# A change to a kernel

A Trainium2 kernel in raw Bass. Each change is traced through the code before it is run; then its result is given, and at the end why.

## The inputs

From the reference program:

~~~python
D_MODEL = 1024
BATCH = 1
SEQ = 512
DEPTH = 1
HEAD_DIM = 64
ROPE_DIMS = HEAD_DIM // 4
ROPE_THETA = 500000.0
NORM_EPS = 1e-6
NEG_INF = -1e30
NSA_HEADS = 8
NSA_KV_GROUPS = 2
NSA_Q_PER_KV = NSA_HEADS // NSA_KV_GROUPS
CMP_BLOCK = 32
CMP_STRIDE = 16
CMP_HIDDEN = 256
SLC_BLOCK = 64
SLC_TOPN = 16
FORCE_SCORE = 1e3
WIN = 512
NSA_QBLOCK = 64
DIL_PATTERNS = ((128, 1), (512, 4), (2048, 16))
DIL_GROUPS = len(DIL_PATTERNS)
DIL_HEADS_PER_GROUP = 4
DIL_WIDTH = DIL_HEADS_PER_GROUP * HEAD_DIM
DIL_BLOCK = 128
NSA_Q_COLS = NSA_HEADS * HEAD_DIM
NSA_KV_COLS = NSA_KV_GROUPS * HEAD_DIM
NSA_GATE_COLS = 3 * NSA_HEADS
DIL_COLS = DIL_GROUPS * 3 * DIL_WIDTH
MERGE_COLS = 2 * D_MODEL
IN_COLS = NSA_Q_COLS + 6 * NSA_KV_COLS + NSA_GATE_COLS + DIL_COLS + MERGE_COLS
PEER_HEADS = 8
PEER_NKEYS = 128
PEER_TOPK = 16
PEER_QDIM = 128
PEER_N_EXPERTS = PEER_NKEYS ** 2
PEER_CHUNK = 128
DEPTH_2 = 2
POOL_WIDTH = 512
POOL_WINDOWS = (2, 4, 8, 16)
GLA_HEADS = 4
GLA_DK = 64
def setup_inputs(seed=0):
    out = dict(first_inputs(seed))
    for name, value in second_inputs(seed + 1).items():
        if name != "x":
            out[name + "_2"] = value
    return out
def setup_inputs(seed=0):
    import zlib
    import numpy as np
    out = dict(_drawn_inputs(seed))
    spreads = {}
    factors = {'nsa_q_norm': 3.524,
     'nsa_k_norm': 4.257,
     'dil_q_norm': 3.908,
     'dil_k_norm': 4.141,
     'norm_post_ffn_2': 3.421,
     'pool_scale_2': 9.674,
     'gla_norm_2': 15.795,
     'mla_q_norm_2': 8.0,
     'mla_kv_norm_2': 8.0}
    for name, (base, spread) in spreads.items():
        noise = np.random.default_rng([zlib.crc32(name.encode()), seed]).standard_normal(out[name].shape)
        drawn = base * np.exp(spread * noise) if base else spread * noise
        out[name] = __import__('jax').numpy.asarray(drawn.astype(out[name].dtype))
    for name, factor in factors.items():
        out[name] = (out[name] * factor).astype(out[name].dtype)
    return out
~~~

## The kernel

This version passes the check below. Parts that the changes do not touch are left out, as marked.

~~~python
# ... lines 1 to 4 stand in the diff
F32 = mybir.dt.float32
F32R = mybir.dt.float32r
I32 = mybir.dt.int32
BF16 = mybir.dt.bfloat16
U32 = mybir.dt.uint32
ACT = mybir.ActivationFunctionType
ALU = mybir.AluOpType
AX_X = mybir.AxisListType.X
# ... lines 13 to 21 left out
N_CMP, CMP_ROWS = 31, 32
CMP_BLOCK, CMP_STRIDE, CMP_HIDDEN = 32, 16, 256
KEYS, TOPK, HEADS = 128, 16, 8
Z_Q, Z_KS, Z_KW, Z_DIL, Z_KC, Z_VC, Z_CHUNKS = 0, 4, 5, 6, 18, 19, 20
LAYERS = 2
# ... lines 27 to 33 left out
DIRECT, DENSE = P, SEQ - P
EG = 8
WT = 32
WTT = DENSE // WT
# ... lines 38 to 47 left out
AT_OUT, AT_QUERIES, E0 = AT_UP + DC, AT_UP + 2 * DC, AT_UP + 3 * DC
V0 = E0 + KEYS
# ... lines 50 to 71 stand in the diff
        self.nc, self.stacks = nc, []
    @contextmanager
    def scope(self):
        with ExitStack() as stack:
            self.stacks.append(stack)
            yield
            self.stacks.pop()
    def sb(self, name, shape, dt=F32):
        return self.stacks[-1].enter_context(self.nc.sbuf_tensor(name, shape, dt))
class Steps:
    def __init__(self, eng, sem):
        self.eng, self.sem, self.base, self.n = eng, sem, 0, 0
# ... lines 84 to 95 left out
class Pair:
    def __init__(self, products, masks, parts, weights, extra, values, dst):
        self.products, self.masks, self.parts, self.weights = products, masks, parts, weights
        self.extra, self.values, self.dst = extra, values, dst
def paired_attention(nc, name, C, pairs, scale, cols, places, beside, by_scalar, lead):
    N, SIDES, WIDE, RING = len(pairs), 2, 4 * P, 3
    K, extra = len(pairs[0].parts), int(pairs[0].extra is not None)
    chunks = [extra + -(-len(p.values) // 2) for p in pairs]
    before = [sum(chunks[:n]) for n in range(N + 1)]
    scores, mixed, turned = places
    with Stage(nc, name) as st:
        probs = [st.sb(f"probs{j}", [P, SIDES, cols]) for j in range(2)]
        probs_t = [st.sb(f"probs_t{j}", [P, WIDE]) for j in range(RING)]
        weighted = pairs[0].weights is not None
# ... lines 110 to 120 left out
            return copied_v, before[n] - n * by_scalar + c - by_scalar + 1
        def shape_of(n, c):
# ... lines 123 to 129 stand in the diff
            @block.gpsimd
            def _(pool):
                beside.gpsimd(pool)
            @block.tensor
            def _(pe):
                def score(n):
                    if n >= 1:
                        pe.wait_ge(exp_done, SIDES * n)
                    for bank, q, keys, width in pairs[n].products:
                        for u in range(SIDES):
                            nc.tensor.matmul(scores[:, u, bank:bank + width], q[u], keys[u], start=True, stop=False)
                        for after, at, mask in pairs[n].masks:
                            if after == bank:
                                for u in range(SIDES):
                                    mm = nc.tensor.matmul(scores[:, u, at:at + mask.shape[1]], C.mask_ident, mask, start=False, stop=True)
                    mm.then_inc(scored, 1)
                def turn(n, c):
# ... lines 147 to 149 left out
                    if c < extra:
                        of = pairs[n].extra[0]
                        mm = nc.tensor.transpose(turned[g % 2][0:of.shape[1], 0:P], of, C.ident[:, :])
# ... lines 153 to 159 left out
                def mix(n, c):
# ... lines 161 to 164 left out
                    if c < extra:
                        v = pairs[n].extra[1]
                        mm = nc.tensor.matmul(mixed, v, probs_t[g % RING][0:v.shape[0], 0:P], start=True, stop=False)
# ... lines 168 to 196 left out
            def _(dve):
                V = nc.vector
                steps = Steps(dve, dve_steps)
                def largest(n):
# ... lines 201 to 204 left out
                    for u in range(SIDES):
                        of = scores[:, u, :].rearrange("p (k c) -> p k c", k=K)[:, :, 0:width]
# ... lines 207 to 276 left out
class CompressedWeights:
    HALVES, FIRST = 2, (0, 4)
    def __init__(self, nc, ident, z, k_both, masks, keep, gates, scale, bank, to):
        self.nc, self.ident, self.z, self.k_both, self.masks, self.keep = nc, ident, z, k_both, masks, keep
        self.gates, self.scale, self.bank, self.to = gates, scale, bank, to
# ... lines 282 to 306 left out
    def vector(self, dve, n):
# ... lines 308 to 311 left out
        if n in (1, 5):
# ... lines 313 to 319 left out
            V.tensor_tensor(self.shifted[:, :, :], of, self.top[:, :].unsqueeze(2).to_broadcast(wide), ALU.subtract).then_inc(self.shift_done, 1)
# ... lines 321 to 335 left out
    def scalar(self, act, n):
        if n in (1, 5):
            act.wait_ge(self.shift_done, n // 4 + 1)
            of = self.shifted[:, :, :]
            self.nc.scalar.activation(of, of, ACT.Exp, scale=self.scale).then_inc(self.exp_done, 1)
    def gpsimd(self, pool):
        for h in range(self.HALVES):
# ... lines 343 to 345 left out
            for j in range(2):
                of, to = (x[:, 8 * j:8 * j + 8, :].rearrange("p (t u) c -> p t u c", u=2) for x in (self.shifted, self.kept))
                keep = self.keep.rearrange("p (t c) -> p t c", t=TT).unsqueeze(2).to_broadcast([P, TT, 2, N_CMP])
                self.nc.gpsimd.tensor_tensor(to, of, keep, ALU.mult).then_inc(self.keep_done, 1)
class Stream:
    RAW, RING, AHEAD, LOADS = 4, 3, 2, 7
    def __init__(self, nc, st, pieces):
        self.nc, self.pieces = nc, pieces
        self.raw = [st.sb(f"raw{s}", [P, D], side="right") for s in range(self.RAW)]
        self.hi = [st.sb(f"hi{s}", [P, D], F32R, side="right") for s in range(self.RING)]
        self.lo = [st.sb(f"lo{s}", [P, D], F32R, side="right") for s in range(self.RING)]
        self.arrived = [st.sem(f"arrived{s}") for s in range(self.RAW)]
        self.hi_done, self.lo_done, self.used = st.sem("hi_done"), st.sem("lo_done"), st.sem("used")
# ... lines 359 to 385 left out
class Hidden:
    PLACES = 4
    def __init__(self, nc, st, chunks, h_hi, h_lo, a_dram):
        self.nc, self.chunks, self.h_hi, self.h_lo, self.ps, self.a_dram = nc, chunks, h_hi, h_lo, None, a_dram
        self.gelu = [st.sb(f"gelu{s}", [P, DENSE]) for s in range(self.PLACES)]
        self.gelu_done = st.sem("gelu_done")
        self.stored = [st.sem(f"stored{s}") for s in range(self.PLACES)]
# ... lines 393 to 403 left out
    def activate(self, act, n):
        act.wait_ge(self.chunks.used, E0 + n + 1)
# ... lines 406 to 409 left out
    def store(self, sp, n):
        sp.wait_ge(self.gelu_done, n + 1)
        sp.dma_start(self.a_dram[n], self.gelu[n % self.PLACES][:, :]).then_inc(self.stored[n % self.PLACES], 16)
CHOICE_STEPS = 72
AHEAD, LOADS = Stream.AHEAD, Stream.LOADS
class Pace:
    def __init__(self, dve, chunks, every, first, end):
        self.dve, self.chunks, self.every, self.next, self.end, self.spent = dve, chunks, every, first, end, 0.0
# ... lines 418 to 427 left out
class Direct:
    RING = 6
    SLOTS = HEADS * TOPK
    def __init__(self, nc, st, u_rows, v_rows):
        self.nc, self.u_rows, self.v_rows = nc, u_rows, v_rows
        self.rows = [st.sb(f"rows{s}", [P, D]) for s in range(self.RING)]
        self.tokens = st.sb("tokens", [P, D])
        self.sums = []
        self.at, self.share = st.sb("slot_at", [P, self.SLOTS], U32), st.sb("slot_share", [P, self.SLOTS])
        self.dots = st.sb("slot_dots", [P, self.SLOTS])
        self.landed = [st.sem(f"landed{s}") for s in range(self.RING)]
        self.named, self.row_done, self.gelu_done, self.weight_done, self.summed = (
            st.sem(f"slot_{x}") for x in ("named", "row_done", "gelu_done", "weight_done", "summed"))
# ... lines 441 to 459 left out
        n, V, to, weight = self.SLOTS + j, self.nc.vector, self.sums[j % 2][:, :], self.dots[:, j:j + 1]
# ... lines 461 to 474 left out
def expert_choice(nc, name, C, q, keys_sb, keys_in, chosen, chunks, hidden, direct, ps, ps_t):
# ... lines 476 to 479 left out
    with Stage(nc, name) as st:
# ... lines 481 to 493 left out
        scored, copied, sc_free, exp_ready, exp_done, found_done, turn_done, turn_free, dve_steps = (
            st.sem(x) for x in ("scored", "copied", "sc_free", "exp_ready", "exp_done",
# ... lines 496 to 502 stand in the diff
                for n in range(CHOICE_STEPS - 1):
                    hidden.store(sp, n)
                    chunks.load(sp, E0 + n + LOADS)
            @block.tensor
            def _(pe):
                def score(t):
                    if t >= 1:
                        pe.wait_ge(copied, t)
                    for side in range(2):
                        rows = slice(64 * side, 64 * side + 64)
                        for h in range(HEADS):
                            mm = nc.tensor.matmul(ps[:, side * HEADS + h, :], q[rows, h, t * P:(t + 1) * P],
# ... lines 515 to 561 left out
            def _(dve):
# ... lines 563 to 588 left out
                def sums(first, last, width):
                    shape = [P, HEADS, last - first, width]
# ... lines 591 to 651 left out
class Weighing:
    A_RAW, W_RING = 4, 2
    def __init__(self, st, built, w_dram, a_dram, hidden):
        self.w_dram, self.a_dram, self.hidden = w_dram, a_dram, hidden
        place = built[:, :, :, :].rearrange("p b e t -> p (b e t)")
        width = WTT * EG * WT
        self.wgt = [place[:, s * width:(s + 1) * width].rearrange("p (t m) -> p t m", t=WTT) for s in range(self.W_RING)]
        rest = self.W_RING * width
        self.a_raw = [place[:, rest + s * DENSE:rest + (s + 1) * DENSE] for s in range(self.A_RAW)]
        self.a_in = [st.sem(f"a_in{s}") for s in range(self.A_RAW)]
        self.w_in = [st.sem(f"w_in{s}") for s in range(self.W_RING)]
        self.prod_done = st.sem("prod_done")
    def place_a(self, b):
        return self.a_raw[b % self.A_RAW] if b >= self.A_RAW else self.first[b][:, 0:DENSE]
    def load_a(self, sp, b):
# ... lines 667 to 669 left out
        sp.dma_start(self.place_a(b), self.a_dram[b]).then_inc(self.a_in[b % self.A_RAW], 16)
# ... lines 671 to 681 left out
def expert_tables_and_outputs(nc, name, x, C, C2, chosen, w_dram, chunks, hidden, direct, ps, built, weighing, positions, constants):
    QUAD, TABLES, BUILT = 4, 3, 2
    N, PLACES = DENSE // QUAD, 6
# ... lines 685 to 687 left out
    RING, A_RAW, A_AHEAD, W_RING = chunks.RING, weighing.A_RAW, weighing.A_RAW + 2, weighing.W_RING
    LATE = Direct.SLOTS - DOTS_EARLY
    ROWS, ROWS_OVER = LATE + Direct.SLOTS, KEYS - 6
    with Stage(nc, name) as st:
# ... lines 692 to 702 left out
        angles = Angles(nc, st, C2, positions, constants)
        weighing.first = [angles.angle, angles.turns, *angles.left]
# ... lines 705 to 714 left out
        gelu_at = next(b for b in range(KEYS) if LATE in rows(b))
        def place(quad):
# ... lines 717 to 720 left out
        def wait_home(eng, quad):
# ... lines 722 to 728 stand in the diff
                act.wait_ge(minus_done, 1)
# ... lines 730 to 740 left out
                def take(quad):
                    wait_home(act, quad)
                    act.wait_ge(mm_done, quad + 1)
                    nc.scalar.activation(home(quad), place(quad).rearrange("p t e -> p e t"), ACT.Copy).then_inc(taken_s, 1)
                def high_a(b):
                    act.wait_ge(prod_done, b + 1)
                    if b >= RING:
                        act.wait_ge(chunks.used, V0 + b - RING + 1)
                    nc.scalar.activation(a_hi[b % RING][:, :], prod[b % 2][:, :], ACT.Copy).then_inc(a_hi_done, 1)
                for n in range(first, last):
                    hidden.activate(act, n - 1)
                    chunks.high(act, E0 + n + AHEAD)
# ... lines 753 to 760 left out
                for b in range(KEYS):
                    chunks.high(act, V0 + b + AHEAD)
# ... lines 763 to 773 left out
            def _(dve):
# ... lines 775 to 783 left out
                def take(quad):
                    wait_home(dve, quad)
                    dve.wait_ge(mm_done, quad + 1)
                    V.tensor_copy(home(quad), place(quad).rearrange("p t e -> p e t")).then_inc(taken_v, 1)
# ... lines 788 to 834 left out
            def _(pe):
# ... lines 836 to 847 left out
                for b in range(KEYS):
# ... lines 849 to 860 left out
                    mm.then_inc(chunks.used, 1)
# ... lines 862 to 866 left out
            def _(sp):
                angles.load(sp)
                for n in range(first, last):
                    hidden.store(sp, n - 1)
                    chunks.load(sp, E0 + n - 1 + LOADS)
                    for quad in quads(n - 2):
                        if quad % TILE == TILE - 1:
# ... lines 874 to 876 left out
                            sp.dma_start(w_dram[tt], flat(built[:, tt % BUILT, :, :])).then_inc(stored[tt % BUILT], 16)
# ... lines 878 to 891 left out
class Angles:
    def __init__(self, nc, st, C, positions, constants):
        self.nc, self.C, self.positions, self.rows = nc, C, positions, slice(MLA_ROPE0, MLA_QK)
        self.constants, self.constants_in = constants, st.sem("constants_in")
        self.pos_i = st.sb("pos_i", [P, SEQ], I32)
        self.angle = st.sb("angle", [P, SEQ])
        self.turns = st.sb("turns", [P, SEQ])
        self.left = [st.sb(f"left{j}", [P, SEQ]) for j in range(2)]
        self.pos_in, self.reduced, self.angle_steps = (st.sem(x) for x in ("pos_in", "reduced", "angle_steps"))
    def load(self, sp):
        n = MLA_QK - MLA_ROPE0
        for to, of in self.constants:
            sp.dma_start(to, of).then_inc(self.constants_in, 16)
        sp.dma_start(self.pos_i[self.rows, :], self.positions.partition_broadcast(n)).then_inc(self.pos_in, 16)
    def begin(self, dve):
        V, rows, C = self.nc.vector, self.rows, self.C
# ... lines 908 to 914 left out
    def reduce(self, dve, j):
# ... lines 916 to 922 left out
        angle, turns, left = self.angle[rows, :], self.turns[rows, :], self.left[j][rows, :]
# ... lines 924 to 926 left out
        steps.after(V.scalar_tensor_tensor(out=left, in0=turns, scalar=-c1, in1=angle, op0=ALU.mult, op1=ALU.add))
# ... lines 928 to 933 left out
        to = (self.C.sin2, self.C.cos2)[j]
        self.nc.scalar.activation(to[self.rows, :], self.left[j][self.rows, :], ACT.Sin)
class Gates:
    PLACES = 4
    def __init__(self, nc, stream, at, x_hi, x_lo, x_rstd, bank, m, gate_dram, stored, taken):
        self.nc, self.stream, self.at, self.x_hi, self.x_lo, self.x_rstd = nc, stream, at, x_hi, x_lo, x_rstd
        self.bank, self.m, self.gate_dram, self.stored, self.taken = bank, m, gate_dram, stored, taken
# ... lines 941 to 944 left out
    def store(self, sp, c):
        sp.wait_ge(self.taken, c + 1)
        s = c % self.PLACES
        sp.dma_start(self.gate_dram[c], self.m[:, s, :]).then_inc(self.stored[s], 16)
# ... lines 949 to 970 left out
class GatesByUnit:
    def __init__(self, gates, slots, left=None):
        self.gates, self.slots, self.left = gates, slots, left
# ... lines 974 to 999 left out
class GatesByPair(GatesByUnit):
    def vector(self, dve, n):
        if n in self.slots:
            self.gates.stream.low(dve, self.gates.at(self.slots[n]) + 2)
        if n == 0 and self.left is not None:
# ... lines 1005 to 1008 left out
def pool_and_gla(nc, name, C, y, values, w_a2, w_pool, scale, m, head_root, bank, gates):
# ... lines 1010 to 1015 left out
    with Stage(nc, name) as st:
# ... lines 1017 to 1029 left out
        (w_in, wp_in, ones_done, low_done, gates_mm, size_done, log_done, cum_mm, exp_done, dec_done, turn_mm, end_done,
         att_mm, att_done, kv_mm, state_done, out_mm, out_taken, squared, summed, rooted, diff_done, pool_mm, pool_taken,
         act_steps, dve_steps) = (
            st.sem(x) for x in ("w_in", "wp_in", "ones_done", "low_done", "gates_mm", "size_done", "log_done", "cum_mm",
                                "exp_done", "dec_done", "turn_mm", "end_done", "att_mm", "att_done", "kv_mm",
# ... lines 1035 to 1041 stand in the diff
                sp.dma_start(wp_sb[:, :, :], w_pool).then_inc(wp_in, 16)
                for c in range(9):
# ... lines 1044 to 1251 left out
def latent_products(nc, name, C, gains, y, head_rstd, m, v, q, k, bank, stream, at, gates):
    rows, all_rows, nope = slice(MLA_ROPE0, MLA_QK), slice(0, MLA_QK), slice(0, MLA_ROPE0)
    N = MLA_HEADS + 1
# ... lines 1255 to 1258 left out
    with Stage(nc, name) as st:
# ... lines 1260 to 1263 left out
        (hi_done, lo_done, tok_mm, tok_done, inverted, mm_done, taken, spread, normed, silu_done, turn_done, sin_done,
# ... lines 1265 to 1271 stand in the diff
                for n in (at_uk, at_uk + 1, at_uv):
# ... lines 1273 to 1430 left out
class Packed:
    def __init__(self, tile, layout):
        self.tile, self.at, col = tile, {}, 0
        for name, width in layout:
            self.at[name] = (col, col + width)
            col += width
# ... lines 1437 to 1441 left out
    return sum(w for _, w in layout)
# ... lines 1443 to 1498 left out
def lay_chunks(w, cols=None):
    if cols is not None:
        w = np.concatenate([w, np.zeros((w.shape[0], 1), w.dtype)], 1)[:, cols]
    K, N = w.shape
# ... lines 1503 to 1505 left out
def layout(x):
# ... lines 1507 to 1560 left out
    side_by_side = lambda w, n: w.reshape(-1, n, P, w.shape[2]).transpose(0, 2, 1, 3).reshape(-1, P, n * w.shape[2])
# ... lines 1562 to 1564 left out
    a["l_up"] = all_of(lambda n: np.stack([lay_chunks(x[of][n]).reshape(DC // 2, 2, P, 4 * P) for of in ("w_a_2", "w_b_2", "w_c_2")],
                                          1).transpose(0, 1, 3, 2, 4).reshape(BRANCHES * DC // 2, P, D))
    for to, of in (("l_wo", "w_o_2"), ("l_down", "w_ffn_down_2")):
        a[to] = all_of(lambda n, of=of: lay_chunks(x[of][n]))
    a["l_gu"] = all_of(lambda n: lay_chunks(x["w_ffn_gu_2"][n], gu_cols))
    return a
def norm_tiles(gains):
    out = [(Z_Q + n, gains["q"]) for n in range(4)] + [(Z_KS, gains["k1"]), (Z_KW, gains["k2"])]
    for g in range(3):
        out += [(Z_DIL + 4 * g + n, (gains["dq"] if n < 2 else gains["dk"])[:, g:g + 1]) for n in range(4)]
# ... lines 1575 to 1583 left out
def project_first(nc, name, A, C, consts, x, gains, h_hi, h_lo, x_rstd, z, gate_rows, head_rstd, tok, stream, bank):
    BANKS = 4
    with Stage(nc, name) as st:
        zsq = [st.sb(f"zsq{j}", [P, SEQ]) for j in range(2)]
        x_in = [st.sem(f"x_in{k}") for k in range(DC)]
        res = Residual(nc, st, C, x, gains["norm1"], h_hi, h_lo, x_rstd, z[:, 10:18, :], None, False, x_in)
        total, toks, heads = bank[4], bank[5][:, 0:2 * TT], bank[6]
        gains_in, shared_in, const_in, masks_in, taken, tok_mm, zsquared, hsummed, rooted = (
# ... lines 1592 to 1598 stand in the diff
                    sp.dma_start(x[:, k, :], A["x_t"][:, k, :]).then_inc(x_in[k], 16)
# ... lines 1600 to 1620 left out
            def _(pe):
# ... lines 1622 to 1629 left out
                for n in range(2, N_FIRST):
                    if n == 5:
                        pe.wait_ge(res.rstd_done, 1)
                        for t, at in enumerate(slices(TT) + [slice(r, SEQ, 4) for r in range(4)]):
                            mm = nc.tensor.matmul(toks[:, t:t + 1], x_rstd[:, at], C.ident[:, 0:1], start=True, stop=True)
# ... lines 1635 to 1672 left out
            def _(dve):
                def take(n):
                    dve.wait_ge(stream.used, n + 1)
                    if n == G_AT:
                        nc.vector.tensor_tensor(gate_rows, bank[n % BANKS][0:24, :], x_rstd[0:24, :], ALU.mult).then_inc(taken, 1)
                        return
                    nc.vector.tensor_tensor(z[:, chunk_at(n), :], bank[n % BANKS], x_rstd, ALU.mult).then_inc(taken, 1)
# ... lines 1680 to 1693 left out
def rope_and_compress(nc, name, A, C, gains, h_hi, h_lo, z, gate_rows, head_rstd, tok, v_tok, v4_tok, gates, k_cmp, v_cmp,
                      k_both, stream, bank, places):
    PER, BLOCKS, PAIRS = SEQ // CMP_STRIDE, 2 * (SEQ // CMP_STRIDE) - 1, CMP_STRIDE // 2
    tiles = norm_tiles(gains)
# ... lines 1698 to 1700 left out
    with Stage(nc, name) as st:
# ... lines 1702 to 1724 left out
        crossed = (crossed0, crossed1)
        N = len(tiles)
# ... lines 1727 to 1733 stand in the diff
                    sp.dma_start(cross[c][64:P, :], source[c][0:64, :]).then_inc(crossed[c], 16)
                    sp.dma_start(cross[c][0:64, :], source[c][64:P, :]).then_inc(crossed[c], 16)
# ... lines 1736 to 1738 left out
                for n in range(N):
                    if piece_at(n) is not None:
                        stream.load(sp, piece_at(n) - 1 + LOADS)
            @block.tensor
            def _(pe):
                mmul = nc.tensor.matmul
                def spread_heads(n):
# ... lines 1746 to 1748 left out
                    of = pick[n % 2][0:2 * N, :]
                    mmul(spread, of, r_hi[0:2 * N, :], start=True, stop=False)
                    mmul(spread, of, r_lo[0:2 * N, :], start=False, stop=True).then_inc(spread_done, 1)
# ... lines 1752 to 1828 left out
            def _(act):
                S = nc.scalar
                def take_values(to, of):
                    for t in range(TT):
                        S.activation(to[:, t, :], bank[t], ACT.Copy, scale=tok[:, of + t:of + t + 1]).then_inc(v_taken, 1)
# ... lines 1834 to 1887 left out
            def _(dve):
                V = nc.vector
                steps = Steps(dve, c_steps)
                def pair(c):
# ... lines 1892 to 1895 left out
                    for half in range(2):
                        rows = slice(64 * half, 64 * half + 64)
                        for g in range(2):
                            of = (source[c] if g == half else cross[c])[rows, :].rearrange("p (b j h) -> p b j h", j=PAIRS, h=2)
# ... lines 1900 to 1972 left out
    C, view = Constants(), Packed(shared, SHARED)
    C.ident, C.ones, C.iota, C.eps = (view[n] for n in ("ident", "ones", "iota", "eps"))
    view = Packed(const1, CONST1)
    C.heads, C.turn, C.cos, C.sin, C.two_rows = (view[n] for n in ("heads", "turn", "cos", "sin", "two_rows"))
    C.mask_ident = masks["ident"]
    return C
def attention_part(nc, A, x, C, stream, consts, gains, view, masks, gate_dram, gate_stored, gate_taken, y_nsa, y_dil):
    mem = Memory(nc)
    sb = mem.sb
    with mem.scope(), nc.psum_tensor("first_ps", [P, 8 * 512], F32) as ps:
# ... lines 1983 to 1986 left out
        h_hi, h_lo, x_rstd = sb("h1_hi", [P, DC, SEQ], F32R), sb("h1_lo", [P, DC, SEQ], F32R), sb("x1_rstd", [P, SEQ])
# ... lines 1988 to 1996 left out
        merge_gates = Gates(nc, stream, lambda c: AT_MERGE_GATES + c, h_hi, h_lo, x_rstd[:, :], bank[7:8], ring, gate_dram,
# ... lines 1998 to 2000 left out
        dilated(nc, C, masks, z, v_tok, v4_tok, [slice(r, SEQ, 4) for r in range(4)], y_dil, ps, beside)
        pairs, halves = [], (slice(0, 64), slice(64, P))
        for n in range(NSA_PAIRS):
            for t in range(TT):
                w, at = (t + 1) * P, slice(t * P, (t + 1) * P)
                q = [z[rows, Z_Q + n, at] for rows in halves]
                pairs.append(Pair(
                    products=[(512 * j, q, [z[rows, of, 0:w] for rows in halves], w) for j, of in enumerate((Z_KS, Z_KW))],
# ... lines 2009 to 2015 left out
def up_and_out(nc, name, C, stream, y_nsa, y_dil, x, gains, h_hi, h_lo, x_rstd, gate_dram, gate_stored):
    PLACES = 4
    with Stage(nc, name) as st:
# ... lines 2019 to 2024 left out
        ps = st.ps("ps", [P, 8 * 512])
# ... lines 2026 to 2031 left out
                                "hi_done", "squared", "summed", "low_done"))
# ... lines 2033 to 2039 stand in the diff
                    if c >= PLACES:
                        sp.wait_ge(taken, 2 * (c - PLACES) + 2)
                    for j in range(2):
                        sp.dma_start(gate[place(c, j)][:, :], gate_dram[DC * j + c]).then_inc(gate_here[place(c, j)], 16)
# ... lines 2044 to 2081 left out
            def _(act):
# ... lines 2083 to 2095 left out
                for d in range(DC):
# ... lines 2097 to 2100 left out
                    nc.scalar.activation(h_hi[:, d, :], x[:, d, :], ACT.Copy, scale=gains["norm2"][:, d:d + 1]).then_inc(hi_done, 1)
# ... lines 2102 to 2105 left out
                nc.scalar.activation(x_rstd, x_total, ACT.Sqrt, bias=C.eps[:, 0:1], scale=1.0 / D)
            @block.vector
            def _(dve):
# ... lines 2109 to 2115 left out
                def next_low(d):
                    dve.wait_ge(hi_done, d + 1)
                    V.scalar_tensor_tensor(out=h_lo[:, d, :], in0=x[:, d, :], scalar=gains["norm2"][:, d:d + 1],
                                           in1=h_hi[:, d, :].bitcast(F32), op0=ALU.mult, op1=ALU.subtract).then_inc(low_done, 1)
                for c in range(DC):
# ... lines 2121 to 2125 left out
                    V.tensor_tensor(total[c % 2][:, :], bank[2 * (c % 2)], gate[place(c, 0)][:, :], ALU.mult).then_inc(taken, 1)
                    V.tensor_tensor(term[c % 2][:, :], bank[2 * (c % 2) + 1], gate[place(c, 1)][:, :], ALU.mult).then_inc(taken, 1)
# ... lines 2128 to 2137 left out
def queries(nc, name, C, stream, x, gain, h_hi, h_lo, x_rstd, n_hi, n_lo, q, direct, load_keys):
    BANKS, PLACES = 4, 3
    with Stage(nc, name) as st:
        normed = [st.sb(f"normed{j}", [P, SEQ]) for j in range(PLACES)]
        ps = st.ps("ps", [P, BANKS * 512 + D])
        bank = [ps[:, at] for at in slices(BANKS, 512)]
# ... lines 2144 to 2150 stand in the diff
                for n in range(DC):
                    stream.load(sp, AT_QUERIES + n - 1 + LOADS)
# ... lines 2153 to 2173 left out
            def _(dve):
# ... lines 2175 to 2178 left out
                V.reciprocal(x_rstd, x_rstd).then_inc(inverted, 1)
                dve.wait_ge(inverted, 1)
                for n in range(DC):
# ... lines 2182 to 2184 left out
                    V.scalar_tensor_tensor(out=normed[n % PLACES][:, :], in0=x[:, n, :], scalar=gain[:, n:n + 1], in1=x_rstd,
                                           op0=ALU.mult, op1=ALU.mult).then_inc(norm_done, 1)
                    stream.low(dve, AT_QUERIES + n + 2)
                    if n >= 1:
                        low(n - 1)
# ... lines 2190 to 2202 stand in the diff
            hidden = Hidden(nc, st, chunks, h_hi, h_lo, a_dram)
            direct = Direct(nc, st, A["u_rows"], A["v"])
            with nc.sbuf_tensor("chosen", [P, 3, DENSE], F32) as chosen:
                with nc.sbuf_tensor("peer_q", [P, DC, SEQ], F32) as q:
                    queries(nc, "queries", C, chunks, x, gains["norm2"], next_hi, next_lo, x_rstd, h_hi, h_lo, q, direct, load_keys)
                    place.close()
                    ps = st.ps("ps", [P, 8 * 512])
                    bank = [ps[:, 512 * j:512 * j + 512] for j in range(8)]
                    hidden.ps = [bank[j][:, 0:DENSE] for j in range(2)]
                    expert_choice(nc, "choice", C, q, keys_sb, keys_in, chosen, chunks, hidden, direct,
                                  ps[:, 1024:3072].rearrange("p (h k) -> p h k", k=KEYS), bank[6])
                built = late.enter_context(nc.sbuf_tensor("built", [P, 2, KEYS, WT], F32, side="right"))
                weighing = Weighing(st, built, w_dram, a_dram, hidden)
                expert_tables_and_outputs(nc, "mix", x, C, C2, chosen, w_dram, chunks, hidden, direct, bank, built, weighing,
                                          A["positions"], constants2)
# ... lines 2218 to 2221 left out
def idle_products(nc, C, out, n):
    of = C.mask_ident.unsqueeze(1).to_broadcast([P, 4, P])
    for _ in range(n):
        nc.tensor.matmul(out.rearrange("p (a c) -> p a c", a=4), C.mask_ident, of, start=True, stop=True)
def slices(n, width=P):
    return [slice(k * width, (k + 1) * width) for k in range(n)]
class Residual:
    def __init__(self, nc, st, C, x, gain, hi, lo, rstd, m, m_rstd, adds, x_in=None):
        self.nc, self.C, self.x, self.gain, self.hi, self.lo = nc, C, x, gain, hi, lo
        self.rstd, self.m, self.m_rstd, self.adds, self.x_in = rstd, m, m_rstd, adds, x_in
        self.scaled, self.added, self.hi_done, self.lo_done, self.squared, self.summed, self.rooted, self.rstd_done = (
            st.sem(f"x_{x}") for x in ("scaled", "added", "hi_done", "lo_done", "squared", "summed", "rooted", "rstd_done"))
# ... lines 2234 to 2257 left out
        self.nc.scalar.activation(self.rstd, ps, ACT.Sqrt, bias=self.C.eps[:, 0:1], scale=1.0 / D).then_inc(self.rooted, 1)
# ... lines 2259 to 2271 left out
class Leaving:
    def __init__(self, nc, st, C, m, gain, rstd, acc):
        self.nc, self.C, self.m, self.gain, self.rstd, self.acc = nc, C, m, gain, rstd, acc
        self.sq, self.root_of_one = st.sb("m_sq", [P, SEQ]), st.sb("root_of_one", [P, 1])
        self.kept, self.squared, self.added, self.summed, self.rooted = (
            st.sem(f"m_{x}") for x in ("kept", "squared", "added", "summed", "rooted"))
# ... lines 2278 to 2288 left out
        before = self.sq_of(0) if d == 1 else self.acc
# ... lines 2290 to 2303 left out
        self.nc.scalar.activation(self.rstd, ps, ACT.Sqrt, bias=self.C.eps[:, 0:1], scale=1.0 / D).then_inc(self.rooted, 1)
# ... lines 2305 to 2332 left out
def project(nc, name, C, residual_of, stream, first, y, v_gla, bank):
    BANKS = 4
    with Stage(nc, name) as st:
# ... lines 2336 to 2339 left out
        def chunk_at(n):
# ... lines 2341 to 2347 stand in the diff
                    stream.load(sp, first + n - 1 + LOADS)
# ... lines 2349 to 2425 left out
def merge_and_out(nc, name, C, stream, first, y, wide_hi, wide_lo, m, rstd, x_rstd, gain, gate_dram, gate_stored):
# ... lines 2427 to 2429 left out
    with Stage(nc, name) as st:
        y_hi, y_lo = st.sb("y_hi", [P, 12, SEQ], F32R), st.sb("y_lo", [P, 12, SEQ], F32R)
        leave = Leaving(nc, st, C, m, gain, rstd, x_rstd)
        ps = st.ps("ps", [P, 8 * 512])
# ... lines 2434 to 2438 left out
        def term(n):
# ... lines 2440 to 2446 stand in the diff
                    for o in range(2):
# ... lines 2448 to 2450 left out
                        sp.dma_start(y[:, gate_at[s], :], gate_dram[DC * j + 2 * pair + o]).then_inc(gate_here[s], 16)
# ... lines 2452 to 2558 left out
def ffn(nc, name, C, residual_of, stream, first, m, m_rstd, gain):
    BANKS = 6
    with Stage(nc, name) as st:
# ... lines 2562 to 2564 left out
        ps = st.ps("ps", [P, 8 * 512])
# ... lines 2566 to 2570 left out
            return m[:, i % 2, :]
        def up_of(i):
# ... lines 2573 to 2579 stand in the diff
                    stream.load(sp, first + n - 1 + LOADS)
            @block.tensor
# ... lines 2582 to 2675 left out
                            leave.add(dve, d)
                leave.invert(dve)
# ... lines 2678 to 2684 stand in the diff
                    nc.vector.tensor_tensor(m[:, k, :], m[:, k, :], m_rstd, ALU.mult).then_inc(scaled, 1)
                scale(0)
# ... lines 2687 to 2697 left out
def second_constants(const, masks):
    view = Packed(const, CONST2)
    C = Constants()
    C.ident, C.ones, C.eps, C.cum, C.rev, C.same = (view[n] for n in ("ident", "ones", "eps", "cum", "rev", "same"))
    C.turn2, C.inv_freq, C.quarter = view["turn2"], view["inv_freq"], view["quarter"]
# ... lines 2703 to 2716 stand in the diff
def one_layer(nc, st, A, x, C, gains, gate_dram, stream, m, m_rstd, x_rstd, l):
    mem = Memory(nc)
    sb = mem.sb
# ... lines 2720 to 2725 left out
    def wide(name):
        return (nc.sbuf_tensor(f"{name}_hi{l}", [P, DC, SEQ], F32R, side="right"),
                nc.sbuf_tensor(f"{name}_lo{l}", [P, DC, SEQ], F32R, side="right"))
    def residual(gain, hi, lo, adds):
        return lambda st: Residual(nc, st, C, x, gains[gain], hi, lo, x_rstd, m, m_rstd, adds)
    with ExitStack() as rest:
        with mem.scope():
            y = sb(f"y{l}", [P, Y_CHUNKS, SEQ])
            with mem.scope():
                v = sb(f"v{l}", [P, TT, SEQ])
                hi_of, lo_of = wide("h3")
                with hi_of as h_hi, lo_of as h_lo, nc.psum_tensor(f"mid_ps{l}", [P, 8 * 512], F32) as ps:
                    bank = [ps[:, cols] for cols in slices(8, 512)]
                    project(nc, f"proj{l}", C, residual("pre_mix", h_hi, h_lo, l > 0), stream, first, y, v, bank)
                    gates = Gates(nc, stream, lambda c: at_mid + MID_ORDER.index(("gate", c)), h_hi, h_lo, x_rstd, bank[0:2], m,
                                  gate_dram, gate_stored, gate_taken)
                    pool_and_gla(nc, f"gla{l}", C, y, v, A["l_a2"][l], A["l_pool"][l], gains["pool"], m, m_rstd, bank, gates)
                    with mem.scope():
                        q, k = sb(f"q2{l}", [P, MLA_HEADS, SEQ]), sb(f"k2{l}", [P, MLA_HEADS, SEQ])
                        latent_products(nc, f"latent{l}", C, gains, y, m_rstd, m, v, q, k, bank, stream, at, gates)
# ... lines 2746 to 2748 left out
            h_hi, h_lo = (rest.enter_context(t) for t in wide("h4"))
            merge_and_out(nc, f"merge{l}", C, stream, at_merge, y, h_hi, h_lo, m, m_rstd, x_rstd, gains["post_mix"],
                          gate_dram, gate_stored)
        ffn(nc, f"ffn{l}", C, residual("pre_ffn", h_hi, h_lo, True), stream, at_merge + N_MERGE, m, m_rstd,
            gains["post_ffn"])
GATE_PAIRS = (0, 1, 2, 3, 5, 7, 9, 11, 13, 14, 15)
def latent_attention(nc, name, C, y, q, k, v, places, beside):
    pairs = []
    for i in range(MLA_HEADS // 2):
        for t, at in enumerate(slices(TT)):
            w = (t + 1) * P
            pairs.append(Pair(
# ... lines 2761 to 2764 left out
def program(nc, A, out):
    w_dram = nc.dram_tensor("expert_weights", [WTT, P, KEYS * WT], F32, kind="Internal").ap()
# ... lines 2767 to 2777 stand in the diff
                shared, gains1_sb = sb("shared_sb", [P, width_of(SHARED)]), sb("gains1_sb", [P, width_of(GAINS1)])
                gains1 = Packed(gains1_sb, GAINS1)
                with mem.scope():
                    y_nsa, y_dil = sb("y_nsa", [P, 4, SEQ]), sb("y_dil", [P, 2, SEQ])
                    gate_stored = [st.sem(f"gate_stored{s}") for s in range(Gates.PLACES)]
                    with mem.scope():
# ... lines 2784 to 2790 left out
                    const2 = st.sb("const2", [P, width_of(CONST2)], side="right")
                    gains2 = st.sb("gains2", [P, LAYERS, width_of(GAINS2)], side="right")
                    masks2 = st.sb("masks2", [P, width_of(MASKS2)], BF16, side="right")
                    C2 = second_constants(const2, Packed(masks2, MASKS2))
                    C2.cos2, C2.sin2 = (st.sb(n, [P, SEQ], side="right") for n in ("cos2", "sin2"))
                    place.enter_context(nc.sbuf_tensor("next_place", [P, 56], F32, side="right"))
                    next_hi, next_lo = (place.enter_context(nc.sbuf_tensor(n, [P, DC, SEQ], F32R, side="right"))
                                        for n in ("next_hi", "next_lo"))
                    x_rstd = place.enter_context(nc.sbuf_tensor("x2_rstd", [P, SEQ], F32, side="right"))[:, :]
# ... lines 2800 to 2807 stand in the diff
    nc = bacc.Bacc("TRN2", target_bir_lowering=False, num_devices=1)
    arrays = layout({n: np.asarray(v) for n, v in inputs.items()})
    A = {n: nc.dram_tensor(n, a.shape, mybir.dt.from_np(a.dtype), kind="ExternalInput").ap() for n, a in arrays.items()}
# ... lines 2811 to 2814 left out
~~~

## The check

Each version is built for the chip and then run in the instruction-level simulator with its race detector on. The run must end, and the outputs must be finite and agree with the reference within bounds. A version can fail by a data race, a semaphore race, a deadlock, NaN or inf, wrong values, a read of memory that it has not written, or a refusal by the build. The simulator fills memory that was never written with NaN and refuses most reads of bytes that still belong to an earlier tile.

## Change 1, to the kernel above

~~~diff
--- before.py
+++ after.py
@@ -1,4 +1,5 @@
 from contextlib import ExitStack, contextmanager
+import itertools
 import numpy as np
 import concourse.bass as bass
 from concourse import mybir
@@ -50,22 +51,42 @@
 def flat(ap):
     return ap.rearrange("p a b -> p (a b)")
 class Stage:
+    turns = itertools.count()
     def __init__(self, nc, name):
         self.nc, self.name, self.sems, self.stack = nc, name, [], ExitStack()
+        self.end = next(self.turns) % 2
     def __enter__(self):
         self.stack.__enter__()
         return self
     def sem(self, name):
-        self.sems.append(self.nc.alloc_semaphore(f"{self.name}_{name}"))
+        of = self.nc.free_semaphores
+        self.sems.append(self.nc.alloc_semaphore(f"{self.name}_{name}", num=max(of) if self.end else min(of)))
+        return self.sems[-1]
+    def sb(self, name, shape, dt=F32, side=None):
+        return self.stack.enter_context(self.nc.sbuf_tensor(f"{self.name}_{name}", shape, dt, side=side))
+    def ps(self, name, shape):
+        return self.stack.enter_context(self.nc.psum_tensor(f"{self.name}_{name}", shape, F32))
+    def block(self):
+        return self.nc.Block(no_gpsimd_drain=True)
+    def __exit__(self, *what):
+        if what[0] is None:
+            self.nc.clear_and_free_semaphores(self.sems)
+        return self.stack.__exit__(*what)
+class Around:
+    def __init__(self, nc, name, sems):
+        self.nc, self.name, self.sems, self.stack = nc, name, sems, ExitStack()
+    def __enter__(self):
+        self.stack.__enter__()
+        return self
+    def sem(self, name):
+        of = sorted(self.nc.free_semaphores)
+        self.sems.append(self.nc.alloc_semaphore(f"{self.name}_{name}", num=of[len(of) // 2]))
         return self.sems[-1]
     def sb(self, name, shape, dt=F32, side=None):
         return self.stack.enter_context(self.nc.sbuf_tensor(f"{self.name}_{name}", shape, dt, side=side))
     def ps(self, name, shape):
         return self.stack.enter_context(self.nc.psum_tensor(f"{self.name}_{name}", shape, F32))
     def __exit__(self, *what):
-        if what[0] is None:
-            self.nc.clear_and_free_semaphores(self.sems)
-            self.nc.all_engine_barrier()
         return self.stack.__exit__(*what)
 class Memory:
     def __init__(self, nc):
@@ -123,7 +144,7 @@
             return (pairs[n].extra[0].shape[1], P) if c < extra else (P, SIDES * P * len(blocks_of(n, c)))
         def blocks_of(n, c):
             return pairs[n].values[2 * (c - extra):2 * (c - extra) + 2]
-        with nc.Block() as block:
+        with st.block() as block:
             @block.sync
             def _(sp):
                 beside.sync(sp)
@@ -496,7 +517,7 @@
                                 "found_done", "turn_done", "turn_free", "dve_steps"))
         def found_of(t, j):
             return found[t % 2][:, j, :].rearrange("p (h k) -> p h k", h=HEADS)
-        with nc.Block() as block:
+        with st.block() as block:
             @block.sync
             def _(sp):
                 chunks.load(sp, E0 - 1 + LOADS)
@@ -722,7 +743,7 @@
             tt = quad // TILE
             if tt >= BUILT and quad % TILE < 2:
                 eng.wait_ge(stored[tt % BUILT], 16 * (tt // BUILT))
-        with nc.Block() as block:
+        with st.block() as block:
             @block.scalar
             def _(act):
                 nc.scalar.activation(minus[:, :], chosen[:, 0, :], ACT.Copy, scale=-1.0).then_inc(minus_done, 1)
@@ -1035,7 +1056,7 @@
                                 "state_done", "out_mm", "out_taken", "squared", "summed", "rooted", "diff_done", "pool_mm",
                                 "pool_taken", "act_steps", "dve_steps"))
         V, S = nc.vector, nc.scalar
-        with nc.Block() as block:
+        with st.block() as block:
             @block.sync
             def _(sp):
                 sp.dma_start(w_sb[:, :], w_a2).then_inc(w_in, 16)
@@ -1265,7 +1286,7 @@
          cos_done, item_done) = (
             st.sem(x) for x in ("hi_done", "lo_done", "tok_mm", "tok_done", "inverted", "mm_done", "taken", "spread",
                                 "normed", "silu_done", "turn_done", "sin_done", "cos_done", "item_done"))
-        with nc.Block() as block:
+        with st.block() as block:
             @block.sync
             def _(sp):
                 gates.sync(sp, 9)
@@ -1592,7 +1613,7 @@
             st.sem(x) for x in ("gains_in", "shared_in", "const_in", "masks_in", "taken", "tok_mm", "zsquared", "hsummed", "rooted"))
         def chunk_at(n):
             return n if n < G_AT else n - 1
-        with nc.Block() as block:
+        with st.block() as block:
             @block.sync
             def _(sp):
                 def load_x(k):
@@ -1727,7 +1748,7 @@
         SMALL = 4
         def piece_at(n):
             return AT_V + n if n < AT_V4 + V_PIECES - AT_V else None
-        with nc.Block() as block:
+        with st.block() as block:
             @block.sync
             def _(sp):
                 for c in range(2):
@@ -2033,7 +2054,7 @@
         rows = [y_nsa[:, k, :] for k in range(4)] + [y_dil[:, k, :] for k in range(2)]
         def place(c, j):
             return 2 * (c % PLACES) + j
-        with nc.Block() as block:
+        with st.block() as block:
             @block.sync
             def _(sp):
                 def load_gates(c):
@@ -2144,7 +2165,7 @@
         turned = ps[:, BANKS * 512:]
         inverted, taken, norm_done, hi_done, lo_done, turn_done = (
             st.sem(x) for x in ("inverted", "taken", "norm_done", "hi_done", "lo_done", "turn_done"))
-        with nc.Block() as block:
+        with st.block() as block:
             @block.sync
             def _(sp):
                 load_keys(sp)
@@ -2190,13 +2211,13 @@
                     dve.wait_ge(stream.used, AT_QUERIES + n + 1)
                     V.tensor_tensor(q[:, n, :], bank[n % BANKS], x_rstd, ALU.mult).then_inc(taken, 1)
                 low(DC - 1)
-def expert_part(nc, A, x, C, C2, gains, w_dram, a_dram, chunks, constants2, next_hi, next_lo, x_rstd, place):
+def expert_part(nc, A, x, C, C2, gains, w_dram, a_dram, chunks, constants2, next_hi, next_lo, x_rstd, place, sems):
     mem = Memory(nc)
     sb = mem.sb
     with mem.scope(), ExitStack() as late:
         h_hi, h_lo = sb("h2_hi", [P, DC, DENSE], F32R), sb("h2_lo", [P, DC, DENSE], F32R)
         keys_sb = sb("keys", [P, KEYS])
-        with Stage(nc, "experts") as st:
+        with Around(nc, "experts", sems) as st:
             keys_in = st.sem("keys_in")
             def load_keys(sp):
                 sp.dma_start(keys_sb[:, :], A["subkeys"]).then_inc(keys_in, 16)
@@ -2341,7 +2362,7 @@
             return n if n < GV_AT else n - GV_PIECES
         def is_gv(n):
             return GV_AT <= n < GV_AT + GV_PIECES
-        with nc.Block() as block:
+        with st.block() as block:
             @block.sync
             def _(sp):
                 for n in range(N_PROJECT):
@@ -2440,7 +2461,7 @@
             return m[:, n % 2, :]
         def so_far(c):
             return m[:, 4 + c % 4, :]
-        with nc.Block() as block:
+        with st.block() as block:
             @block.sync
             def _(sp):
                 def load_gates(pair, j):
@@ -2573,7 +2594,7 @@
             return m[:, 2 + i % 2, :]
         def both_of(i):
             return m[:, 4 + i % 2, :]
-        with nc.Block() as block:
+        with st.block() as block:
             @block.sync
             def _(sp):
                 for n in range(N_FFN):
@@ -2678,7 +2699,7 @@
 def finish_x(nc, name, x, m, m_rstd, out):
     with Stage(nc, name) as st:
         scaled, added, stored = (st.sem(x) for x in ("scaled", "added", "stored"))
-        with nc.Block() as block:
+        with st.block() as block:
             @block.vector
             def _(dve):
                 def scale(k):
@@ -2703,14 +2724,14 @@
     C.inv_count = view["inv_count"].rearrange("p (g t) -> p g t", g=len(POOL_WINDOWS))
     C.mask_ident, C.causal = masks["ident"], masks["causal"]
     return C
-def layers(nc, A, x, C, gains2, gate_dram, stream, out):
+def layers(nc, A, x, C, gains2, gate_dram, stream, out, sems):
     with ExitStack() as base:
         right = lambda name, shape, dt=F32: base.enter_context(nc.sbuf_tensor(name, shape, dt, side="right"))
         right("right_place", [P, 56])
         base.enter_context(nc.sbuf_tensor("left_place", [P, 40], F32))
         m, m_rstd, x_rstd = right("m_rows", [P, DC, SEQ]), right("m_rstd", [P, SEQ]), right("x_rstd", [P, SEQ])
         for l in range(LAYERS):
-            with Stage(nc, f"layer{l}") as st:
+            with Around(nc, f"layer{l}", sems) as st:
                 one_layer(nc, st, A, x, C, Packed(gains2[:, l, :], GAINS2), gate_dram[l], stream, m, m_rstd[:, :],
                           x_rstd[:, :], l)
         finish_x(nc, "finish", x, m, m_rstd[:, :], out)
@@ -2767,11 +2788,11 @@
     a_dram = nc.dram_tensor("expert_hidden", [KEYS, P, DENSE], F32, kind="Internal").ap()
     gate_dram = [nc.dram_tensor(f"gates{l}", [BRANCHES * DC, P, SEQ], F32, kind="Internal").ap() for l in range(LAYERS)]
     merge_dram = nc.dram_tensor("merge_gates", [N_MERGE_GATES, P, SEQ], F32, kind="Internal").ap()
-    mem = Memory(nc)
+    mem, sems = Memory(nc), []
     sb = mem.sb
     with mem.scope():
         x = sb("x_sb", [P, DC, SEQ])
-        with Stage(nc, "stream") as st:
+        with Around(nc, "stream", sems) as st:
             st.sb("ring_place", [P, 48], side="right")
             stream = Stream(nc, st, first_pieces(A) + expert_pieces(A) + layer_pieces(A))
             with mem.scope(), ExitStack() as place:
@@ -2800,8 +2821,10 @@
                     up_and_out(nc, "up", C1, stream, y_nsa, y_dil, x, gains1, next_hi, next_lo, x_rstd, merge_dram, gate_stored)
                 expert_part(nc, A, x, C1, C2, gains1, w_dram, a_dram, stream,
                             [(const2[:, :], A["const2"]), (masks2[:, :], A["masks2"].bitcast(BF16)), (gains2[:, :, :], A["gains2"].rearrange("l p g -> p l g"))],
-                            next_hi, next_lo, x_rstd, place)
-            layers(nc, A, x, C2, gains2, gate_dram, stream, out)
+                            next_hi, next_lo, x_rstd, place, sems)
+            layers(nc, A, x, C2, gains2, gate_dram, stream, out, sems)
+            nc.clear_and_free_semaphores(sems)
+            nc.all_engine_barrier()
 def kernel(**inputs):
     import concourse.bacc as bacc
     from concourse.bass_utils import run_bass_kernel_spmd
~~~

### Trace

1. The diff, hunk by hunk.
- Import: `itertools`.
- `Stage`: a class counter `turns`; `self.end` is 0 or 1; `sem` takes the lowest or highest free number. `block()` passes `no_gpsimd_drain=True`. `__exit__` keeps `clear_and_free_semaphores` and loses `all_engine_barrier()`.
- `Around`: semaphores from the middle of the free numbers, collected in a shared list, with nothing cleared on exit.
- Thirteen stage bodies (paired attention, choice, tables, gla, latent, first projection, rope, up, queries, project, merge, ffn, finish): `nc.Block()` becomes `st.block()`.
- `expert_part`, `layers`, `program`: "experts", "layer{l}" and "stream" become `Around`; `sems` is passed down; one clear and one barrier stand at the end.
No SBUF or PSUM shape, bank or index changes.

2. Counter. `turns = itertools.count()` is a class attribute, and `next(self.turns)` advances the one iterator, so constructions give ends 0, 1, 0, 1. Does nesting break the alternation? The three stages that enclosed others are exactly those turned into `Around`, which does not advance the counter. Each remaining `with Stage(...)` that is printed holds its own block, so consecutive stages take opposite ends. In `layers` the last ffn is followed by "finish", again one apart. The suspicion of two neighbours with one parity closes on `self.end = next(self.turns) % 2`.

3. Reuse after a clear. Stage n ends with its block, then a clear with no barrier behind it. Stage n+1 begins at once. Take the first projection as n = 0: its lowest numbers are cleared. Rope (n = 1) takes `max(of)` each time, so an engine already incrementing in rope touches none of the numbers being cleared. The next stage (n = 2) takes `min(of)` and gets those numbers back. Between the clear and that use stands rope's block exit: the engine that clears must run its own part of that block and arrive at its end before any engine leaves. The clear is earlier in that engine's program, so it is before stage 2. The same holds for a middle trip, project, gla, latent, and for the last, ffn then finish. This rests on the block end being an all-engine meeting, which the old code needed as well: its clear preceded the explicit barrier, so only the block end could order the old clear after other engines' waits.

4. Can both ends meet? Long-lived semaphores: Stream has 4 `arrived` and 3 others, 7; `gate_stored` 4 and `gate_taken` 1. Experts: `keys_in` 1, Hidden 1 + 4, Direct 6 + 5, Weighing 4 + 2 + 1, together 24. Each layer has a `gate_stored` list and a taken count; the exact number is in left-out lines, about 5. That is 36 plus about 10, some 46. The largest printed stage list is gla with about 27 names; project has Residual's 8 and a few more. Two neighbours hold perhaps 50. The Trainium skill overview gives 256 hardware semaphores per NeuronCore. Reserved numbers are not printed, but about 100 in use leaves wide room. Not freeing experts' 24 before layers adds to the total without filling it.

5. Could `Around.sem` take a number just freed by a Stage and not yet safely cleared? Weighing is built after choice exits: `num=of[len(of) // 2]`. With n free, sorted, the index is the middle. Choice used one end to a depth of about nine plus whatever its left-out lines add; queries used the other end. With well over 100 free, the middle is tens of entries away from either. The same applies to layer0 after the "mix" stage, and layer1 after the first ffn. Closed by that index, given the room of step 4.

6. Layer semaphores. Formerly `layer0` was cleared before `layer1`; now `layer1` allocates fresh numbers while layer0's remain held. Each starts at zero, and names differ by `f"layer{l}"`. Waits such as `16 * (...)` on `gate_stored[s]` in layer 1 therefore start from zero, as before. `gate_dram[l]` also differs per layer. No count carries over.

7. Does any engine still wait on a long-lived semaphore when `nc.clear_and_free_semaphores(sems)` runs? It comes after `layers(...)`, whose last act is `finish_x` with a block. All waits on Stream and layer semaphores stand in earlier blocks. The following `nc.all_engine_barrier()` closes the program and also orders finish's own clear. `sems` is mutated by `self.sems.append`, and the same list object is passed to each `Around`, so every number is in it.

8. Memory reuse without the second barrier. `self.stack.__exit__` returns stage n's SBUF to the allocator, and stage n+1 writes it. Is an engine in n+1 able to write while another still reads in n? The block end stands between, and the clear touches no memory. `place.close()` after `queries` frees `next_hi`, `next_lo`, `x_rstd`; these were last touched inside queries' block. Right-side `built` is entered after choice's block. SP's DMAs still in flight across a stage are ordered by semaphore waits, then as now: for example Stream loads by `arrived`, hidden stores by `stored`, gate stores by `gate_stored`, and those semaphores live in `Around` and are untouched.

9. `no_gpsimd_drain=True`: what does Pool leave unfinished? The Trainium skill's GPSIMD reference says completion gates what waits on an instruction's semaphore and does not hold the next Pool instruction. So a Pool compute whose result nobody awaits could outlive the block. Printed Pool compute is `nc.gpsimd.tensor_tensor(to, of, keep, ALU.mult).then_inc(self.keep_done, 1)`, four in all (two halves, two each). It writes `kept`, whose consumer must await `keep_done` before reading; the waiting line is left out. Since `kept` goes on to be summed or multiplied within the attention, the last count of 4 is naturally awaited before the block end. Its increments are then over before the clear.

10. Pool DMAs in Direct gather into `rows{s}` with `landed[s]`, both in `Around`. Per the Trainium skill's DMA page only the full 16 means that the data landed; the cover for the gathers is the consumer's wait. Gathers crossing from choice into mix meet the same semaphores uncleared. Pool lines in gla or other stages, if any, are left out, and no verdict can be drawn from them.

11. Would a stage clear meet a late DMA increment? `w_in`, `wp_in`, `x_in` and `crossed` belong to stages. Their loads feed operands read in the same stage, so they must be awaited. Finish's `stored` and mix's `stored` are cleared at stage end as before, with the same clear position relative to the block end.

12. Weighing. Nothing printed fails. The riskiest new access is stage n+1's first increment running beside stage n's unfenced clear, closed by `num=max(of) if self.end else min(of)` and by the next block end before the same end is used again. What remains open is the undrained Pool with its left-out waits. The forecast is that the version passes.

Verdict before the run: it passes the check (chance of passing: 85 in 100).

### Result

The version passed the check. It also gave the right result on a Trainium2 chip.

## Why change 1 passed

A near version failed with a semaphore race:

~~~text
SemaphoreRace: SP (I-5361) increments semaphore 112:experts_keys_in from 0 to 16 but is not ordered after Pool (I-5357), which cleared it: on hardware the increment may land before that and be discarded.
~~~

From that version to this one:

~~~diff
--- before.py
+++ after.py
@@ -80,5 +80,6 @@
         return self
     def sem(self, name):
-        self.sems.append(self.nc.alloc_semaphore(f"{self.name}_{name}"))
+        of = sorted(self.nc.free_semaphores)
+        self.sems.append(self.nc.alloc_semaphore(f"{self.name}_{name}", num=of[len(of) // 2]))
         return self.sems[-1]
     def sb(self, name, shape, dt=F32, side=None):
~~~

`Stage.__exit__` still calls `clear_and_free_semaphores`, but the `all_engine_barrier()` after it is gone. Nothing then orders the clear before another engine's first increment in the next stage, so a number must not be used again until something, here a later block end, has ordered the clear. That rule comes from the message: an increment not ordered after the clear may be discarded.

Neighbouring stages obey it through `num=max(of) if self.end else min(of)`, with `self.end` alternating. The tightest spot is `keys_in`. It is allocated on entry to `expert_part`, directly after the `up` stage has cleared its own numbers, and `load_keys(sp)` is the first thing SP does in the `queries` block.

In the near version `Around.sem` let the allocator choose. `experts_keys_in` became semaphore 112, which Pool (I-5357) had cleared, and SP (I-5361) raised it to 16 without being ordered after that. The clear is likely the one ending `up`; the message does not name the stage. With `num=of[len(of) // 2]` the `Around` semaphores come from the middle of the free numbers, while the stages work inward from the two ends, and this run reports no race on any of them. The chip run also gave the right result.

The trace in hindsight. The forecast was right. Steps 3 and 5 decided it: opposite ends for neighbouring stages, the middle for `Around`. Step 5 tested Weighing and the layers but passed over `keys_in`, the semaphore that the near version lost; the same index closes it.

Step 4's "about 27 names" for gla recounts to 26, and its sum of 36 long-lived semaphores stands.

The room between ends and middle rested on unprinted reserved numbers and stage lists. Step 3 took the block end as an all-engine meeting. Steps 9 to 11 leaned on left-out waits for the Pool product, the gathers and the stage loads. The passing run shows no race from any of these in the simulator, and the separate chip run gave the right result.

To carry over. When a barrier after a semaphore clear is removed, follow each freed number to its next allocation and first increment, and check that a block end or another barrier lies between; include semaphores allocated outside the stages, such as one raised by the first DMA of the next block.
